# A change to a kernel

A Trainium2 kernel in raw Bass. Each change is traced through the code before it is run; then its result is given, and at the end why.

## The inputs

From the reference program:

~~~python
D_MODEL = 2048
BATCH = 1
SEQ = 256
DEPTH = 2
N_MIXERS = 4
WIDTH = D_MODEL
EPS = 1e-6
CONV_WIDTH = 31
HG_HEAD_DIM = 128
HG_HEADS = WIDTH // HG_HEAD_DIM
HG_CHUNK = 64
DA_HEAD_DIM = 128
DA_HEADS = WIDTH // (2 * DA_HEAD_DIM)
DA_V_DIM = 2 * DA_HEAD_DIM
ROPE_THETA = 500000.0
ROPE_DIM = DA_HEAD_DIM // 4
Q_BLOCK = 128
FN_GROUPS = 8
FN_GROUP_DIM = WIDTH // FN_GROUPS
N_CONV = len(range(0, DEPTH, N_MIXERS))
N_HGRN = len(range(1, DEPTH, N_MIXERS))
N_DIFF = len(range(2, DEPTH, N_MIXERS))
N_FNET = len(range(3, DEPTH, N_MIXERS))
DEPTH_2 = 1
NUM_MIXERS = 2
ATT_HEAD_DIM = 64
ATT_Q_HEADS = D_MODEL // ATT_HEAD_DIM
ATT_KV_HEADS = ATT_Q_HEADS // 8
ATT_GROUP = ATT_Q_HEADS // ATT_KV_HEADS
WINDOW = 128
ATT_BLOCK = WINDOW
ROPE_THETA_2 = 10000.0
QKV_WIDTH = (ATT_Q_HEADS + 2 * ATT_KV_HEADS) * ATT_HEAD_DIM
SSM_D_INNER = 2 * D_MODEL
SSM_HEAD_DIM = 64
SSM_HEADS = SSM_D_INNER // SSM_HEAD_DIM
SSM_GROUPS = 8
SSM_HEADS_PER_GROUP = SSM_HEADS // SSM_GROUPS
def setup_inputs(seed=0):
    out = dict(first_inputs(seed))
    for name, value in second_inputs(seed + 1).items():
        if name != "x":
            out[name + "_2"] = value
    return out
def setup_inputs(seed=0):
    import zlib
    import numpy as np
    out = dict(_drawn_inputs(seed))
    spreads = {}
    factors = {'conv_norm': 3.629,
     'conv_dw_b': 2.884,
     'conv_ln_g': 4.503,
     'conv_ln_b': 5.29,
     'hgrn_o_norm': 5.939,
     'mixer_norm_2': 8.0,
     'ffn_norm_2': 6.002,
     'attn_q_norm_2': 8.0,
     'attn_k_norm_2': 8.0,
     'attn_sinks_2': 41.104}
    for name, (base, spread) in spreads.items():
        noise = np.random.default_rng([zlib.crc32(name.encode()), seed]).standard_normal(out[name].shape)
        drawn = base * np.exp(spread * noise) if base else spread * noise
        out[name] = jnp.asarray(drawn.astype(out[name].dtype))
    for name, factor in factors.items():
        out[name] = (out[name] * factor).astype(out[name].dtype)
    return out
~~~

## The kernel

This version passes the check below. Parts that the changes do not touch are left out, as marked.

~~~python
from contextlib import ExitStack
import numpy as np
import concourse.bass as bass
from concourse import mybir
F32 = mybir.dt.float32
F32R = mybir.dt.float32r
I32 = mybir.dt.int32
ACT = mybir.ActivationFunctionType
ALU = mybir.AluOpType
AX = mybir.AxisListType
P = 128
D = 2048
S = 256
TB = S // P
KT = D // P
GC = 512
# ... lines 17 to 25 left out
HPG = GC // P
# ... lines 27 to 38 left out
ACT_TAKES = 4
# ... lines 40 to 48 left out
class Phase:
    def __init__(self, iters, per_iter, chunk0, pair0, uses0, chunks=CPG, columns=4):
# ... lines 51 to 57 left out
        self.last = {k: i for i, (k, c) in enumerate(self.seq) if c == chunks - 1}
# ... lines 59 to 69 left out
    def done(self, j, k):
        return self.base(j) + self.last[k] + 1
    def first_reads(self, k):
        return k == 0 or self.in_parts and k == self.columns
    def use(self, j, k):
        return self.uses0[self.pair(k)] + j * self.uses_per[self.pair(k)] + k // 2
    def end(self, k):
        return self.last[self.segment(k)] + 1
def phases():
    out, chunk, pair, uses = {}, 0, 0, [0, 0]
    for name, iters, per, more in (
            ("conv_ab", 4, 2, {}), ("conv_z", 1, 4, {}), ("conv_out", 1, 4, {}), ("hgrn", 4, 4, {}),
            ("hgrn_z", 1, 4, {}), ("hgrn_out", 1, 4, {}), ("kv_q", 1, 5, {}), ("att_out", 1, 8, {"chunks": CPG // 2}),
            ("gate_up", FJ, 2, {}), ("down", 1, 4, {"chunks": FCH})):
        out[name] = Phase(iters, per, chunk, pair, uses, **more)
        pair = out[name].pair(iters * per)
        chunk, uses = out[name].chunk1, out[name].uses1
    return out
def is_first(j):
    return isinstance(j, int) and j == 0
class Hooks(dict):
    def put(self, tick, step):
        self.setdefault(tick, []).append(step)
        return self
    def later(self, ticks):
        return Hooks({t - ticks: steps for t, steps in self.items() if t >= ticks})
    def with_(self, other):
        for t, steps in other.items():
            self.setdefault(t, []).extend(steps)
        return self
def build(nc, t, out):
    ph = phases()
    ctx = ExitStack()
    with ctx:
        def sb(stack, name, shape, dt=F32):
            return stack.enter_context(nc.sbuf_tensor(name, shape, dt))
        def sem(name):
            return ctx.enter_context(nc.semaphore(name))
        raw = sb(ctx, "raw", [P, SLOTS, CK, GC])
        w_hi = sb(ctx, "w_hi", [P, SLOTS, CK, GC], F32R)
        w_lo = sb(ctx, "w_lo", [P, SLOTS, CK, GC], F32R)
        x = sb(ctx, "x", [P, TB, D])
        h_hi = sb(ctx, "h_hi", [P, KT, S], F32R)
        h_lo = sb(ctx, "h_lo", [P, KT, S], F32R)
        fg = sb(ctx, "fg", [P, TB, GC])
        ident = sb(ctx, "ident", [P, P])
        feat = sb(ctx, "feat", [P, KT, ROWS])
        eps = sb(ctx, "eps", [P, 2])
        ssq = sb(ctx, "ssq", [P, TB, 4])
        rms = sb(ctx, "rms", [P, 2, TB])
        rs = sb(ctx, "rs", [P, 4, TB])
        none = sb(ctx, "none", [P, 2])
        norm0 = sb(ctx, "norm0", [P, KT])
# ... lines 123 to 128 stand in the diff
        sb(mix, "align_masks", [P, (len(LEVELS) + 2 - ACT_TAKES) * QUARTER])
        wmask = sb(mix, "wmask", [P, 3 * P])
        inv_freq = sb(mix, "inv_freq", [P, HD // 2])
        onorm = sb(mix, "onorm", [P, P])
        qkn = sb(mix, "qkn", [P, 2, HD])
        sinks = sb(mix, "sinks", [P, QH])
        posi = sb(mix, "posi", [P, TB], I32)
        lbt = sb(mix, "lbt", [P, 2, 2, KT])
        lbj = sb(mix, "lbj", [P, 2, 2, HPG])
        cs = sb(mix, "cs", [P, 2, TB, HD // 2])
        sb(mix, "align_low", [P, 40])
        conv_s = ExitStack()
        y_lo = sb(conv_s, "y_lo", [P, KT, S], F32R)
        vpad = sb(conv_s, "vpad", [P, KT, VP])
        cy = sb(conv_s, "cy", [P, KT, S])
        szt = sb(conv_s, "szt", [P, KT, S])
        atok = sb(conv_s, "atok", [P, TB, GC])
        sg = sb(conv_s, "sg", [P, TB, GC])
        xT = szt
        sq = sb(conv_s, "sq", [P, TB, GC])
        ln_std = sb(conv_s, "ln_std", [P, S])
        ln_rstd = sb(conv_s, "ln_rstd", [P, S])
        conv_s.close()
        hs = ExitStack()
        o_all = sb(hs, "o_all", [P, 4, TB, GC])
        qtok = sb(hs, "qtok", [P, TB, GC])
        aftok = sb(hs, "aftok", [P, TB, GC])
        abtok = sb(hs, "abtok", [P, TB, GC])
        vtok = sb(hs, "vtok", [P, TB, GC])
        sz = sb(hs, "sz", [P, TB, GC])
        qT = sb(hs, "qT", [P, HPG, S])
        kf = sb(hs, "kf", [P, HPG, S])
        kb = sb(hs, "kb", [P, HPG, S])
        Bc = sb(hs, "Bc", [P, HPG, S])
        Xc = sb(hs, "Xc", [P, HPG, S])
        E = sb(hs, "E", [P, 2, 2, HPG, S])
        ST = sb(hs, "ST", [P, 2, HPG, 2, P])
        SB = sb(hs, "SB", [P, HPG, 2, QUARTER])
        sb(hs, "align_blocks", [P, HPG, 2, QUARTER])
        back = sb(hs, "back", [P, 2, HPG])
        ssh = sb(hs, "ssh", [P, 3, 2 * HPG])
        powers = sb(hs, "powers", [P, 2 * HPG])
        gate_rows = (aftok, abtok, qtok, sz)
        lf_back = qtok[:, :, :].rearrange("p a (b c) -> p (a b) c", c=S)
        hs.close()
        yl2 = ExitStack()
        hy_lo = sb(yl2, "hy_lo", [P, KT, S], F32R)
        apad = sb(yl2, "apad", [P, 5, TB, GC])
        PT = sb(yl2, "PT", [P, 8, 3 * P])
        kvtok = PT[:, :, :].rearrange("p a b -> p (a b)")[:, 0:TB * GC].rearrange("p (a b) -> p a b", a=TB)
        aq = sb(yl2, "aq", [P, TB, GC])
        vrows = apad[:, 3:5, :, :].rearrange("p a b (c d) -> p (a b c) d", d=KVH * HD)
        asq = apad[:, 0, :, :]
        ar = apad[:, 1, :, :]
        kdup = apad[:, 3, :, :].rearrange("p a (b c d) -> p a b c d", b=KVH, c=2)
        kT = sb(yl2, "kT", [P, KVH, S])
        aqT = sb(yl2, "aqT", [P, 4, S])
        sm = sb(yl2, "sm", [P, 9, 4 * P])
        rot = sb(yl2, "rot", [P, 2, 4, TB, HD // 2])
        ang = sb(yl2, "ang", [P, 3, TB, HD // 2])
        posf = sb(yl2, "posf", [P, TB])
        ast = sb(yl2, "ast", [P, 9, 16])
        yl2.close()
        mix.close()
        f_hi = sb(ctx, "f_hi", [P, FKT, S], F32R)
        f_lo = sb(ctx, "f_lo", [P, FKT, S], F32R)
        fq = sb(ctx, "fq", [P, TB, GC])
        fT = sb(ctx, "fT", [P, HPG, S])
        acc = ctx.enter_context(nc.psum_tensor("acc", [P, 2, TB, GC], F32))
# ... lines 198 to 203 stand in the diff
        hi_ready, split_ready, chunk_used = sem("hi_ready"), sem("split_ready"), sem("chunk_used")
        pair_free = [sem("pair_free0"), sem("pair_free1")]
        small_in, table_in, x_in = sem("small_in"), sem("table_in"), [sem(f"x_in{k}") for k in range(4)]
        const_ready, feat_in, xT_in = sem("const_ready"), sem("feat_in"), [sem(f"xT_in{k}") for k in range(len(TURNED_PARTS))]
        first_hi, first_lo = sem("first_hi"), sem("first_lo")
        norm0_in = sem("norm0_in")
        powers_in = sem("powers_in")
        lb_diff, lb_ready = sem("lb_diff"), sem("lb_ready")
        x_done = sem("x_done")
        n_sq, n_ms, n_std, n_rstd, n_q, n_M, n_T, n_hi, n_lo = (
            sem(f"norm_{s}") for s in ("sq", "ms", "std", "rstd", "quarters", "moved", "T", "hi", "lo"))
        c_a, c_sg, c_v, c_T, c_pad, c_tap = (sem(f"conv_{s}") for s in ("a", "sg", "v", "T", "pad", "tap"))
        c_msum, c_mcopy, c_vcopy, c_vfold = (sem(f"ln_{s}") for s in ("msum", "mcopy", "vcopy", "vfold"))
        c_z, c_zT, c_zc, c_mean, c_d, c_sq, c_var, c_std, c_n, c_act, c_g, c_hi, c_lo = (
            sem(f"ln_{s}") for s in ("z", "zT", "zc", "mean", "d", "sq", "var", "std", "n", "act", "g", "hi", "lo"))
        g_raw, g_q, g_M, g_act, g_lb, g_D, g_E, g_G, g_mm, g_S = (
            sem(f"hgrn_{s}") for s in ("raw", "quarters", "moved", "act", "lb", "D", "E", "G", "mm", "S"))
        g_sb, g_K = sem("hgrn_blocks"), sem("hgrn_keys")
        g_av, g_o, g_ss, g_std, g_on, g_zr, g_z, g_y, g_yT, g_hi, g_lo = (
            sem(f"hgrn_{s}") for s in ("av", "o", "ss", "std", "on", "zr", "z", "y", "yT", "yhi", "ylo"))
        a_cs, a_ang, a_ev, a_sq, a_ss, a_std, a_rp, a_T, a_cp = (
            sem(f"att_{s}") for s in ("cs", "ang", "ev", "sq", "ss", "std", "rope", "T", "cp"))
        a_s, a_sm, a_m, a_p, a_inv, a_n, a_pt, a_o, a_hi, a_lo = (
            sem(f"att_{s}") for s in ("s", "sm", "m", "p", "inv", "n", "pt", "o", "yhi", "ylo"))
        a_rows = sem("att_rows")
        def probabilities(h):
            return sm[:, h, P:2 * P], sm[:, h, 2 * P:4 * P]
        def mixed(i):
            return T[:, :, 2 * i * QUARTER:2 * (i + 1) * QUARTER]
        def by_quarters(t, kt):
            return t[:, kt, :].rearrange("p (b a i) -> p a b i", b=TB, a=4)
        def with_sink(h):
            s = sm[:, :, :].rearrange("p a b -> p (a b)")
            return s[:, 4 * P * h + P - 1:4 * P * h + 2 * P], s[:, 4 * P * h + 2 * P:4 * P * h + 4 * P + 1]
        f_g, f_q, f_M, f_h, f_l = (sem(f"ffn_{s}") for s in ("g", "quarters", "moved", "hi", "lo"))
        out_ready, out_done, half_done = sem("out_ready"), sem("out_done"), sem("half_done")
        def by_channel(t):
            return t.rearrange("p a (b c) -> p (a b) c", c=S)
        x_quarters = (None, atok[:, :, :], sm[:, 0:2, :], aq[:, :, :])
        x_moved = (None, 2 * (by_channel(sq[:, :, :]),), 2 * (by_channel(sm[:, 2:4, :]),), (by_channel(ar), by_channel(asq)))
        def on_tensor(s):
            return 1 if s == 3 else 3
        def x_turned(s, k, q):
            if k >= on_tensor(s):
                return T[:, 2 * ((3 - k) % 2) + q // 2, (q % 2) * S:(q % 2 + 1) * S]
            return x_moved[s][k % 2][:, q, :]
        def own_block(t, a, b):
            return t[a * QUARTER:(a + 1) * QUARTER, :, :].rearrange("p t (k b i) -> p t k b i", k=HPG, b=4)[:, :, :, b, :]
        def turned_block(t, a, b):
            return t[b * QUARTER:(b + 1) * QUARTER, :, :].rearrange("p k (t a i) -> p t k a i", t=TB, a=4)[:, :, :, a, :]
        def rounded(ap):
            return ap.bitcast(F32)
        def flat(ap):
            return ap.rearrange("p a b -> p (a b)")
# ... lines 258 to 265 left out
        def _(sp):
# ... lines 267 to 276 left out
            def stream(name, j, source, hooks=None):
                base = ph[name].base(j)
                for i, (k, c) in enumerate(ph[name].seq):
# ... lines 280 to 430 left out
        def _(pe):
            def transposes(dst, src, done):
# ... lines 433 to 436 left out
                last.then_inc(done, 1)
# ... lines 438 to 455 left out
            def stream(name, j, hi, lo, hooks=None, need=None):
                p = ph[name]
                base = p.base(j)
                for i, (k, c) in enumerate(p.seq):
# ... lines 460 to 504 left out
                pe.wait_ge(c_v, j + 1)
                if not is_first(j):
                    pe.wait_ge(c_pad, 2 * j)
                transposes(T01, atok, c_T)
            def ab(j):
                if is_first(j):
                    stream("conv_ab", j, h_hi, h_lo, None, normed(0))
                else:
                    stream("conv_ab", j, h_hi, h_lo, Hooks().put((0.5, 1, 4)[j - 1], lambda: v_turn(j - 1)))
            for j in range(4):
                ab(j)
            def z_turn(k):
                pe.wait_ge(c_z, k + 1)
                if k == 0:
                    pe.wait_ge(c_pad, 8)
                else:
                    pe.wait_ge(c_zc, 2 * k)
                transposes(T01, sg, c_zT)
            def quarter(i):
                return slice(i * QUARTER, (i + 1) * QUARTER)
            def mean(q0, q1):
                pe.wait_ge(c_tap, q1 * GROUP_TAPS)
                for kt in range(4 * q0, 4 * q1):
                    last = nc.tensor.matmul(T[quarter(kt % 4), 3, 0:S], ones[:, 0:QUARTER], cy[:, kt, :], start=kt < 4, stop=kt >= KT - 4)
                last.then_inc(c_msum, 1)
            def fold_mean():
                pe.wait_ge(c_mcopy, 1)
                nc.tensor.matmul(T[:, 3, 0:S], ones[:, :], ln_std[:, :], start=True, stop=True).then_inc(c_mean, 1)
            def variance(q):
                pe.wait_ge(c_sq, q + 1)
                for i in range(4):
                    last = nc.tensor.matmul(T[quarter(i), 2, 0:S], ones[:, 0:QUARTER],
                                            (atok, fg, sq)[q % 3].rearrange("p a (b c) -> p (a b) c", c=S)[:, i, :],
                                            start=q == 0, stop=q == 3)
                last.then_inc(c_var, 1)
            def fold_variance():
                pe.wait_ge(c_vcopy, 1)
                nc.tensor.matmul(T[:, 2, 0:S], ones[:, :], ln_rstd[:, :], start=True, stop=True).then_inc(c_vfold, 1)
            at = Hooks().put(4, lambda: v_turn(3))
            for k in range(3):
                at.put(8 * k + 12, lambda k=k: z_turn(k))
            at.put(14, lambda: mean(0, 3)).put(23, lambda: mean(3, 4)).put(23.5, fold_mean)
            for q in range(4):
                at.put((25, 26, 26.5, 27)[q], lambda q=q: variance(q))
            at.put(27.5, fold_variance)
            stream("conv_z", 0, h_hi, h_lo, at)
            stream("conv_out", 0, y_hi, y_lo, Hooks().put(1, lambda: z_turn(3)),
                   lambda c: pe.wait_ge(c_lo, c + 1))
            def level(j, s):
                pe.wait_ge(g_G, 9 * j + s + 1)
                if s == 0:
                    pe.wait_ge(g_M, 3 * j + 3)
# ... lines 557 to 563 stand in the diff
                            last = nc.tensor.matmul(T[:, h // 2, (h % 2) * S + b * P:(h % 2) * S + b * P + P],
                                                    e[:, 0, h, b * P:(b + 1) * P], e[:, 1, h, (1 - b) * P:(2 - b) * P],
                                                    start=True, stop=True)
                            continue
                        n = HB if s == 2 else QUARTER
                        for i in range(P // n):
                            at = b * P + i * n
                            to = b * P + (i ^ 1) * n if s in (2, 3) else at
# ... lines 572 to 578 stand in the diff
                    v = lambda s: vtok[:, s, h * P:(h + 1) * P]
                    for tb in range(TB):
                        o = T[:, tb, h * P:(h + 1) * P]
                        nc.tensor.matmul(o, ST[:, 1, h, tb, :], v(tb), start=True, stop=False)
                        last = nc.tensor.matmul(o, ST[:, 0, h, 1 - tb, :], v(1 - tb), start=False, stop=True)
# ... lines 584 to 591 stand in the diff
                    stream("hgrn", j, h_hi, h_lo, x_turn("conv_out", 1, (c_zc, 8)).later(32), normed(1))
                else:
                    stream("hgrn", j, h_hi, h_lo, process(j - 1))
            for j in range(4):
                qaai(j)
            def gated_turn(k):
                pe.wait_ge(g_y, k + 1)
                if k < 2:
                    pe.wait_ge(*((g_o, 8) if k else (g_S, 36)))
                else:
                    pe.wait_ge(g_lo, 2 * (k - 1))
                transposes(gate_banks(k), gate_rows[k], g_yT)
            at = process(3)
            for k in range(4):
                at.put(GATE_AT[k], lambda k=k: gated_turn(k))
            stream("hgrn_z", 0, h_hi, h_lo, at)
            stream("hgrn_out", 0, y_hi, hy_lo, at.later(32),
                   lambda c: pe.wait_ge(g_lo, 2 * (c // 2 + 1)))
            def k_turn():
                pe.wait_ge(a_rp, 1)
                for h in range(KVH):
                    for tb in range(TB):
                        last = nc.tensor.transpose(T[:, h // 2, (h % 2) * S + tb * P:(h % 2) * S + tb * P + P],
                                                   kdup[:, tb, h, :, :].rearrange("p a b -> p (a b)"), ident[:, :])
                last.then_inc(a_T, 1)
            def q_turn(g):
                pe.wait_ge(a_rp, g + 2)
                pe.wait_ge(a_cp, 2)
                if g:
                    pe.wait_ge(a_sm, 8 * g)
                if g > 1:
                    pe.wait_ge(a_lo, 4 * (g - 1))
                transposes(T01, ar, a_T)
            def scores(g, half):
                pe.wait_ge(a_cp, 2 * (g + 2))
                if half:
                    pe.wait_ge(a_sm, 8 * g + 4)
                for h in range(4 * half, 4 * half + 4, 2):
                    heads = [(a, slice(HD * (a % 2), HD * (a % 2) + HD)) for a in (h, h + 1)]
                    for a, r in heads:
                        nc.tensor.matmul(T[:, a % 4, 0:P], aqT[r, a // 2, 0:P], kT[r, g, 0:P], start=True, stop=True)
                    for a, r in heads:
                        nc.tensor.matmul(T[:, a % 4, P:3 * P], aqT[r, a // 2, P:S], kT[r, g, :], start=True,
                                         stop=True).then_inc(a_s, 1)
            def mix_v(g):
                pe.wait_ge(a_rows, 1)
                pe.wait_ge(a_pt, 4 * g + 4)
                pe.wait_ge(a_sm, 8 * (min(g + 1, 3) + 1))
                if g:
                    pe.wait_ge(a_lo, 4 * g)
                for tb in range(TB):
                    for step in range(5):
# ... lines 644 to 673 left out
        def _(act):
# ... lines 675 to 686 left out
            def evacuate(name, j, k, norm, dst, func=ACT.Copy, done=None):
                act.wait_ge(n_rstd, norm + 1)
                act.wait_ge(chunk_used, ph[name].done(j, k))
                for tb in range(TB):
                    A(dst[:, tb, :], acc[:, ph[name].pair(k), tb, :], func, scale=rs[:, norm, tb:tb + 1]).then_inc(pair_free[ph[name].pair(k)], 1)
                nc.scalar.drain().then_inc(done, 1)
            def first_x_hi(c):
                for k, (a, b) in enumerate(TURNED_PARTS):
# ... lines 695 to 772 left out
            def ln_square(q):
# ... lines 774 to 776 left out
                A(flat((atok, fg, sq)[q % 3]), flat(cy[:, 4 * q:4 * q + 4, :]), ACT.Square).then_inc(c_sq, 1)
# ... lines 778 to 797 left out
            for k in range(3):
                at.put(8 * k + 10, lambda k=k: z_out(k))
            for q in range(4):
                at.put(27 + q // 2, lambda q=q: ln_square(q))
            at.put(26, mean_copy).put(30, variance_copy).put(30, ln_root)
            for k in range(3):
                at.put(8 * k + 15, lambda k=k: z_copy(k))
            stream("conv_z", 0, at)
            at = Hooks().put(0, lambda: ln_act(0)).put(3, lambda: z_out(3)).put(5, lambda: z_copy(3))
            for u in range(8):
                if u < 7:
                    at.put(u, lambda u=u: ln_act(u + 1))
                at.put(u + 1, lambda u=u: ln_hi(u))
            stream("conv_out", 0, at.with_(x_norm("conv_out", 1)))
            def raw_out(j, k, dst):
                if not is_first(j):
                    if k < 2:
                        act.wait_ge(g_M, 3 * (j - 1) + k + 2)
                    elif k == 3:
                        act.wait_ge(g_av, j)
                evacuate("hgrn", j, k, 1, dst, ACT.Copy, g_raw)
            def gates(j, d):
                act.wait_ge(g_M, 3 * j + 1 + d)
                if d == 1:
                    act.wait_ge(g_q, 3 * j + 3)
                s = Bc[:, :, :] if d == 0 else lf_back
                a = (kf, kb)[d][:, :, :]
                A(flat(s), flat(a), ACT.Sigmoid)
                A(flat(a), flat(a), ACT.Sigmoid, scale=-1.0).then_inc(g_act, 1)
            def ln_f(j, d):
                act.wait_ge(g_lb, j + 1)
                act.wait_ge(g_act, 6 * j + 2)
                s = Bc[:, :, :] if d == 0 else lf_back
                for h in range(HPG):
                    last = A(s[:, h, :], s[:, h, :], ACT.Ln, scale=lbj[:, d, 1, h:h + 1], bias=lbj[:, d, 0, h:h + 1])
                last.then_inc(g_act, 1)
            def ln_k(j, d):
                act.wait_ge(g_G, 9 * j + 1)
                k = (kf, kb)[d]
                for h in range(HPG):
                    last = A(k[:, h, :], k[:, h, :], ACT.Ln, scale=lbj[:, d, 1, h:h + 1], bias=eps[:, 1:2])
                last.then_inc(g_act, 1)
            def cross_keys(j):
                act.wait_ge(g_D, 15 * j + 1)
                for h in range(HPG):
                    A(E[:, 0, 0, h, 0:P], kf[:, h, 0:P], ACT.Exp, bias=Bc[:, h, P - 1:P])
                    A(E[:, 0, 0, h, P:S], kb[:, h, P:S], ACT.Exp, bias=back[:, 1, h:h + 1])
            def cross_queries(j):
                for h in range(HPG):
                    A(E[:, 0, 1, h, 0:P], Xc[:, h, 0:P], ACT.Exp, scale=-1.0, bias=Xc[:, h, P:P + 1])
                    last = A(E[:, 0, 1, h, P:S], Bc[:, h, P:S], ACT.Exp, bias=back[:, 0, h:h + 1])
                last.then_inc(g_E, 1)
# ... lines 850 to 856 stand in the diff
                if s == 0:
                    A(SB[:, :, :, :].rearrange("p a b c -> p (a b c)"), T[:, 2, 0:S], ACT.Copy).then_inc(g_S, 1)
                    return
                if s == 1:
                    if not is_first(j):
                        act.wait_ge(g_av, j)
                    A(ST[:, 0, :, :, :].rearrange("p a b c -> p (a b c)"), flat(T01), ACT.Copy).then_inc(g_S, 1)
                    return
                c = LEVELS[s - 2]
                ps = T[:, 2 + s % 2, 0:2 * HPG * c].rearrange("p (a c) -> p a c", c=c)
                for i in range(P // c):
                    r, o = slice(i * c, (i + 1) * c), (i ^ 1) * c
                    last = A(ST[r, 1, :, :, o:o + c].rearrange("p a b c -> p (a b) c"), ps[r, :, :], ACT.Copy)
                last.then_inc(g_S, 1)
            def blocks(j):
                act.wait_ge(g_S, 9 * j + 9)
                for i in range(4):
                    r = slice(i * QUARTER, (i + 1) * QUARTER)
                    last = A(ST[r, 1, :, :, r].rearrange("p a b c -> p (a b) c"),
                             SB[r, :, :, :].rearrange("p a b c -> p (a b) c"), ACT.Copy)
                last.then_inc(g_sb, 1)
            def o_out(j):
                act.wait_ge(g_av, j + 1)
                A(flat(E[:, 1, 0, :, :]), flat(T01), ACT.Copy).then_inc(g_o, 1)
                A(flat(E[:, 1, 1, :, :]), flat(T01), ACT.Square).then_inc(g_o, 1)
            def process(j):
                at = Hooks().put(1, lambda: gates(j, 0)).put(5, lambda: gates(j, 1))
                for d in range(2):
                    at.put(6 + d, lambda d=d: ln_f(j, d)).put(8 + d, lambda d=d: ln_k(j, d))
                at.put(11, lambda: take(j, 0)).put(12, lambda: cross_keys(j)).put(13, lambda: cross_queries(j))
                for s in range(1, 9):
# ... lines 888 to 894 stand in the diff
            def qaai(j):
                at = x_norm("conv_out", 1).later(32) if is_first(j) else Hooks().put(3, lambda: raw_out(j - 1, 3, vtok)).with_(process(j - 1)).with_(rest(j - 2))
                for k, dst in enumerate((aftok, abtok, qtok)):
                    at.put(8 * k + 10, lambda k=k, dst=dst: raw_out(j, k, dst))
                stream("hgrn", j, at)
            qaai(0)
            qaai(1)
            with act.Fori(2, 4) as j:
                qaai(j)
            def hz_out(k):
                act.wait_ge(g_M, 12)
                evacuate("hgrn_z", 0, k, 1, gate_rows[k], ACT.Silu if k == 3 else ACT.Copy, g_zr)
            def hz_silu(k):
                A(flat(gate_rows[k][:, :, :]), flat(gate_rows[k][:, :, :]), ACT.Silu).then_inc(g_z, 1)
            def hz_hi(k):
                act.wait_ge(g_yT, k + 1)
                for b in range(2):
                    A(flat(y_hi[:, 4 * k + 2 * b:4 * k + 2 * b + 2, :]), gate_banks(k)[:, b, :], ACT.Copy).then_inc(g_hi, 1)
            at = Hooks().put(3, lambda: raw_out(3, 3, vtok)).with_(process(3)).with_(rest(2))
            for k in range(4):
                at.put(8 * k + 10, lambda k=k: hz_out(k)).put(GATE_AT[k] + 3, lambda k=k: hz_hi(k))
                if k < 3:
                    at.put(28 + k, lambda k=k: hz_silu(k))
            stream("hgrn_z", 0, at)
            def sines():
                act.wait_ge(a_ang, 1)
                A(cs[:, 0, :, :].rearrange("p a b -> p (a b)"), ang[:, 0, :, :].rearrange("p a b -> p (a b)"), ACT.Sin)
                A(cs[:, 1, :, :].rearrange("p a b -> p (a b)"), ang[:, 1, :, :].rearrange("p a b -> p (a b)"), ACT.Sin).then_inc(a_cs, 1)
            stream("hgrn_out", 0, at.later(32).with_(x_norm("hgrn_out", 2)).put(16, sines))
            def q_out(g):
                if g >= 0:
                    act.wait_ge(a_rp, g + 1)
                evacuate("kv_q", 0, g + 1, 2, kvtok if g < 0 else aq, ACT.Copy, a_ev)
            def q_squares(g):
                if g >= 0:
                    act.wait_ge(a_ss, g + 1)
                w = KVH * HD if g < 0 else GC
                A(asq[:, :, 0:w], (kvtok if g < 0 else aq)[:, :, 0:w], ACT.Square).then_inc(a_sq, 1)
            def k_std():
                act.wait_ge(a_ss, 1)
                A(ast[:, 1, 0:2 * KVH], ast[:, 0, 0:2 * KVH], ACT.Sqrt, scale=1.0 / HD, bias=eps[:, 0:1]).then_inc(a_std, 1)
                A(ast[:, 5, 0:1], eps[:, 0:1], ACT.Exp)
            def qk_copy(g):
                act.wait_ge(a_T, g + 2)
                dst = kT if g < 0 else aqT
                for b in range(2):
                    A(flat(dst[:, 2 * b:2 * b + 2, :]), T[:, b, :], ACT.Copy).then_inc(a_cp, 1)
            def exps(g, i):
                act.wait_ge(a_m, 2 * g + i // 2 + 1)
                for h in (2 * i, 2 * i + 1):
                    for tb, s in enumerate(with_sink(h)):
                        k = 8 * tb + h
# ... lines 947 to 983 left out
        def _(dve):
# ... lines 985 to 1003 left out
            def low(dst, src, hi, done):
                TT(dst, src, rounded(hi), ALU.subtract).then_inc(done, 1)
# ... lines 1006 to 1020 left out
            def residual(name, k):
# ... lines 1022 to 1025 left out
                else:
                    dve.wait_ge(chunk_used, ph[name].done(0, seg))
                for tb in range(TB):
                    if ends and tb:
                        settle().then_inc(out_ready, 1)
                        dve.wait_ge(chunk_used, ph[name].done(0, seg))
# ... lines 1032 to 1034 left out
            def first_part(name, k):
                dve.wait_ge(chunk_used, ph[name].done(0, k))
# ... lines 1037 to 1077 left out
            def bounds_in():
                dve.wait_ge(feat_in, 16)
                for d, (r0, r1) in enumerate(((R_F0, R_F1), (R_B0, R_B1))):
# ... lines 1081 to 1123 left out
                if u < 6:
                    at.put(u, lambda u=u: ln_scale(u + 2))
                at.put(u + 1, lambda u=u: ln_lo(u))
            dve.wait_ge(split_ready, ph["conv_out"].chunk0)
            stream("conv_out", 0, at.with_(x_norm("conv_out", 1)))
            dve.wait_ge(lb_ready, 2)
            V.tensor_scalar(lbt[:, :, 0, :], lbt[:, :, 0, :], LN_MIN, None, ALU.max)
            settle()
            dve.wait_ge(table_in, 16 * 8)
            def bounds_of(j):
                if not is_first(j):
                    dve.wait_ge(g_act, 6 * j)
                V.tensor_copy(lbj[:, :, :, :], lbt[:, :, :, bass.ds(4 * j, 4)]).then_inc(g_lb, 1)
            def diagonal(j):
                dve.wait_ge(g_lb, j + 1)
                dve.wait_ge(g_act, 6 * j + 2)
                for h in range(HPG):
                    V.tensor_scalar(E[:, 1, 1, h, :], kf[:, h, :], lbj[:, 0, 1, h:h + 1], None, ALU.mult)
                settle()
                for h in range(HPG):
                    last = STT(out=E[:, 1, 1, h, :], in0=kb[:, h, :], scalar=lbj[:, 1, 1, h:h + 1],
                               in1=E[:, 1, 1, h, :], op0=ALU.mult, op1=ALU.add)
                last.then_inc(g_G, 1)
            def scan_f(j):
                dve.wait_ge(g_act, 6 * j + 3)
                for h in range(HPG):
                    V.tensor_tensor_scan(Bc[:, h, :], Bc[:, h, :], Bc[:, h, :], 0.0, ALU.add, ALU.bypass)
            def scan_b(j):
                dve.wait_ge(g_act, 6 * j + 4)
                lf = lf_back
                for h in range(HPG):
                    V.tensor_tensor_scan(Xc[:, h, 1:S], lf[:, h, 0:S - 1], lf[:, h, 0:S - 1], 0.0, ALU.add, ALU.bypass)
                V.memset(Xc[:, :, 0:1], 0.0)
                settle()
            def keys(j, d):
                dve.wait_ge(g_act, 6 * j + 5 + d)
                if d == 0:
                    TT(kf[:, :, :], kf[:, :, :], Bc[:, :, :], ALU.subtract)
                else:
                    TT(kb[:, :, :], kb[:, :, :], Xc[:, :, :], ALU.add)
                    V.tensor_scalar(back[:, 0, :], Bc[:, :, P - 1], -1.0, None, ALU.mult)
                    V.tensor_scalar(back[:, 1, :], Xc[:, :, P], -1.0, None, ALU.mult)
                    settle().then_inc(g_D, 1)
            def halves(a, c):
                v = a.rearrange("p h (b two c) -> p (h b) two c", two=2, c=c)
                return v[:, :, 0, :], v[:, :, 1, :]
            def bounds(c):
                n = HPG * S // (2 * c)
                f = halves(Bc[:, :, :], c)[0][:, :, c - 1:c]
                b = halves(Xc[:, :, :], c)[1][:, :, 0:1]
                return f.to_broadcast([P, n, c]), b.to_broadcast([P, n, c])
# ... lines 1175 to 1182 stand in the diff
                kl, kr = halves(kf[:, :, :], c)[0], halves(kb[:, :, :], c)[1]
                gl, gr = halves(e[:, 0, :, :], c)
                ql, qr = halves(e[:, 1, :, :], c)
                TT(ql, rb, bl, ALU.subtract)
                TT(qr, fr, rf, ALU.subtract).then_inc(g_D, 1)
# ... lines 1188 to 1194 stand in the diff
                TT(e[:, 1, :, :], e[:, 1, :, :], qT[:, :, :], ALU.mult).then_inc(g_G, 1)
            def take(j, s):
                settle()
                if s == ACT_TAKES:
                    dve.wait_ge(g_S, 9 * j + s)
                dve.wait_ge(g_mm, 9 * j + s + 1)
                V.memset(none[:, :], 0.0)
                V.copy_predicated(SB[:, :, :, :].rearrange("p a b c -> p (a b) c"),
                                  lmask[:, s - ACT_TAKES, :].unsqueeze(1).to_broadcast([P, 8, QUARTER]),
                                  T[:, 2 + s % 2, 0:S].rearrange("p (a c) -> p a c", c=QUARTER)).then_inc(g_S, 1)
            def o_norm(j):
                dve.wait_ge(g_o, 2 * (j + 1))
                V.tensor_reduce(ssh[:, 0, :], E[:, 1, 1, :, :].rearrange("p a (b c) -> p (a b) c", c=P), AX.X, ALU.add)
                settle()
                V.tensor_scalar(ssh[:, 1, :], ssh[:, 0, :], 1.0 / P, EPS, ALU.mult, ALU.add).then_inc(g_ss, 1)
            def o_scale(j):
                dve.wait_ge(g_std, j + 1)
                e = E[:, 1, 0, :, :].rearrange("p a (b c) -> p (a b) c", c=P)
                TT(e, e, ssh[:, 2, :].unsqueeze(2).to_broadcast([P, 8, P]), ALU.mult)
                settle()
                TT(o_all[:, bass.ds(j, 1), :, :].rearrange("p z a (b c) -> p (z a b) c", c=P), e,
                   onorm[:, :].unsqueeze(1).to_broadcast([P, 8, P]), ALU.mult).then_inc(g_on, 1)
            def process(j, scale_later=0):
# ... lines 1218 to 1229 stand in the diff
            def quarters(j, i):
                dst, src = ((sz, aftok), (aftok, abtok), (abtok, qtok))[i]
                dve.wait_ge(g_raw, 4 * j + i + 1)
                if i == 0 and not is_first(j):
                    dve.wait_ge(g_M, 3 * j - 2)
                for tb in range(TB):
                    V.transpose(dst[:, tb, :], src[:, tb, :])
                settle().then_inc(g_q, 1)
            def qaai(j):
                at = x_norm("conv_out", 1).later(32) if is_first(j) else process(j - 1).with_(rest(j - 2))
                for i in range(3):
                    at.put((28, 30, 31)[i], lambda i=i: quarters(j, i))
                stream("hgrn", j, at)
            qaai(0)
            qaai(1)
            with dve.Fori(2, 4) as j:
                qaai(j)
            def gate(k):
                dve.wait_ge(g_on, k + 1)
                dve.wait_ge(*((g_zr, 4) if k == 3 else (g_z, k + 1)))
                TT(gate_rows[k][:, :, :], gate_rows[k][:, :, :], o_all[:, k, :, :], ALU.mult).then_inc(g_y, 1)
            def z_lo(k):
                for b in range(2):
                    dve.wait_ge(g_hi, 2 * k + b + 1)
                    kk = slice(4 * k + 2 * b, 4 * k + 2 * b + 2)
                    low(flat(hy_lo[:, kk, :]), gate_banks(k)[:, b, :], flat(y_hi[:, kk, :]), g_lo)
            at = Hooks().put(32, lambda: z_lo(0)).with_(process(3, 1)).with_(rest(2))
            for k in range(4):
                at.put((29, 30, 31, 35)[k], lambda k=k: gate(k))
                if k:
                    at.put(GATE_AT[k] + 4, lambda k=k: z_lo(k))
            stream("hgrn_z", 0, at)
            def angles():
                V.tensor_copy(posf[:, :], posi[:, :])
                settle()
                for tb in range(TB):
                    V.tensor_scalar(ang[:, 2, tb, :], inv_freq[:, :], posf[:, tb:tb + 1], None, ALU.mult)
                settle()
                a2 = ang[:, 2, :, :].rearrange("p a b -> p (a b)")
                c1 = 6.28125
                c2 = float(np.float32(TWO_PI - c1).view(np.uint32).__and__(np.uint32(0xFFFFF000)).view(np.float32))
                c3 = TWO_PI - c1 - c2
                magic = 1.5 * 2.0 ** 23
                for i, shift in enumerate((np.pi / 2, 0.0)):
                    a = ang[:, i, :, :].rearrange("p a b -> p (a b)")
                    turns = cs[:, i, :, :].rearrange("p a b -> p (a b)")
                    V.tensor_scalar(turns, a2, 1 / TWO_PI, shift / TWO_PI, ALU.mult, ALU.add)
                    settle()
                    V.tensor_scalar(turns, turns, magic, None, ALU.add)
                    settle()
                    V.tensor_scalar(turns, turns, magic, None, ALU.subtract)
# ... lines 1281 to 1291 left out
            def rotations():
# ... lines 1293 to 1295 left out
                for w in range(2):
                    for i, (f, half) in enumerate(((0, 0), (0, 1), (1, 1), (1, 0))):
# ... lines 1298 to 1347 left out
            def masked(g, half):
# ... lines 1349 to 1351 left out
                for h in range(4 * half, 4 * half + 4):
                    dve.wait_ge(a_s, 8 * g + h + 1)
                    for tb, s in enumerate(probabilities(h)):
# ... lines 1355 to 1397 left out
            def u_out(j):
                dve.wait_ge(f_g, j + 1)
                dve.wait_ge(chunk_used, ph["gate_up"].done(j, 1))
# ... lines 1401 to 1426 left out
def constants():
    i = np.arange(P)
    k, q = i[:, None] % QUARTER, i[None, :QUARTER]
    levels = np.stack([(k // (2 * c) == q // (2 * c)) & (k // c != q // c) for c in LEVELS[ACT_TAKES - 2:]], 1).astype(np.int32)
# ... lines 1431 to 1459 left out
~~~

## The check

Each version is built for the chip and then run in the instruction-level simulator with its race detector on. The run must end, and the outputs must be finite and agree with the reference within bounds. A version can fail by a data race, a semaphore race, a deadlock, NaN or inf, wrong values, a read of memory that it has not written, or a refusal by the build. The simulator fills memory that was never written with NaN and refuses most reads of bytes that still belong to an earlier tile. The race detector takes semaphore waits and drains, with what follows from them, as order. Queue order serves between TensorE's matmuls and transposes, except in the row-tile case below; on another engine it does not order a compute instruction's write after an earlier compute instruction's read, whatever the distance. It also counts as data races, when nothing orders them, two engines on one PSUM bank and 32-partition quadrant, reads included; two matmuls from different row tiles of one tiling mode into one bank and quadrant; and two Pool instructions in which different Q7 cores both read or both write the same 16 partitions, the cores being counted from each operand's start partition. A wait on an engine's compute instruction covers its earlier compute instructions. Most reads of SBUF or PSUM bytes last written under another tensor's name are refused, padding included.

## Change 1, to the kernel above

~~~diff
--- before.py
+++ after.py
@@ -123,6 +123,9 @@
         halves = sb(ctx, "halves", [P, 16])
         sb(ctx, "align_turned", [P, 24])
         mix = ExitStack()
+        more_s = ExitStack()
+        E_more = sb(more_s, "E_more", [P, 2, 2, HPG, S])
+        more_s.close()
         y_hi = sb(mix, "y_hi", [P, KT, S], F32R)
         ones = sb(mix, "ones", [P, P])
         lmask = sb(mix, "lmask", [P, len(LEVELS) + 2 - ACT_TAKES, QUARTER], I32)
@@ -198,6 +201,9 @@
         T = ctx.enter_context(nc.psum_tensor("T", [P, 4, 512], F32))
         T01 = T[:, 0:2, :]
         T23 = T[:, 2:4, :]
+        def operands(s):
+            b = (s - 1) % 4 if s else 1
+            return (E_more if b >= 2 else E)[:, b % 2, :, :, :]
         def gate_banks(k):
             return T01 if k % 2 else T23
         raw_in = [sem(f"raw_in{s}") for s in range(SLOTS)]
@@ -557,7 +563,7 @@
                 if s >= 2:
                     pe.wait_ge(g_K, 7 * j + s - 1)
                     pe.wait_ge(g_S, 9 * j + s - 1)
-                e = E[:, (s + 1) % 2, :, :, :]
+                e = operands(s)
                 for h in range(HPG):
                     for b in range(2):
                         if s == 1:
@@ -572,7 +578,8 @@
                             g, q = (e[:, 1, h, at:at + n], qT[:, h, to:to + n]) if s == 0 else (e[:, 0, h, at:at + n], e[:, 1, h, to:to + n])
                             last = nc.tensor.matmul(T[i * n:(i + 1) * n, 2 + s % 2, (2 * h + b) * n:(2 * h + b + 1) * n],
                                                     g, q, start=True, stop=True)
-                last.then_inc(g_mm, 1)
+                if s != 2:
+                    last.then_inc(g_mm, 2 if s == 1 else 1)
             def av(j):
                 pe.wait_ge(g_sb, j + 1)
                 for h in range(HPG):
@@ -584,8 +591,8 @@
                 last.then_inc(g_av, 1)
             def process(j):
                 at = Hooks().put(8, lambda: level(j, 0))
-                for s in range(1, 9):
-                    at.put(13 if s == 1 else 10 + 2 * s, lambda s=s: level(j, s))
+                for k, s in enumerate((2, 1, 3, 4, 5, 6, 7, 8)):
+                    at.put(14 + 4 * (k // 2), lambda s=s: level(j, s))
                 return at.put(28, lambda: av(j))
             def qaai(j):
                 if is_first(j):
@@ -850,7 +857,7 @@
             def exp(j, s):
                 for i, done in ((1, g_E), (0, g_K)):
                     act.wait_ge(g_D, 15 * j + 2 * s - 1 - i)
-                    e = flat(E[:, (s + 1) % 2, i, :, :])
+                    e = flat(operands(s)[:, i, :, :])
                     A(e, e, ACT.Exp).then_inc(done, 1)
             def take(j, s):
                 act.wait_ge(g_mm, 9 * j + s + 1)
@@ -888,7 +895,7 @@
                     if s > 1:
                         at.put(14 if s == 2 else 11 + 2 * s, lambda s=s: exp(j, s))
                     if s < ACT_TAKES:
-                        at.put(13 + 2 * s, lambda s=s: take(j, s))
+                        at.put((17, 17, 20)[s - 1], lambda s=s: take(j, s))
                 return at.put(29, lambda: blocks(j)).put(31, lambda: o_out(j))
             def rest(j):
                 return Hooks() if isinstance(j, int) and j < 0 else process(j).later(32)
@@ -1175,8 +1182,8 @@
             def width(s):
                 return LEVELS[s - 2]
             def diffs(j, s):
-                e = E[:, (s + 1) % 2, :, :, :]
-                dve.wait_ge(g_mm, 9 * j + s - 1)
+                e = operands(s)
+                dve.wait_ge(g_mm, 9 * j + max(1, s - 3))
                 c = width(s)
                 rf, rb = bounds(c)
                 fr, bl = halves(Bc[:, :, :], c)[1], halves(Xc[:, :, :], c)[0]
@@ -1188,7 +1195,7 @@
                 TT(gl, rf, kl, ALU.add)
                 TT(gr, kr, rb, ALU.subtract).then_inc(g_D, 1)
             def weigh(j, s):
-                e = E[:, (s + 1) % 2, :, :, :]
+                e = operands(s)
                 dve.wait_ge(g_E, 8 * j + s)
                 if s == 1:
                     dve.wait_ge(g_M, 3 * j + 3)
@@ -1218,12 +1225,13 @@
                 at = Hooks().put(2, lambda: bounds_of(j)).put(6, lambda: diagonal(j)).put(8, lambda: scan_f(j)).put(9, lambda: scan_b(j))
                 at.put(10, lambda: keys(j, 0)).put(11, lambda: keys(j, 1)).put(12, lambda: diffs(j, 2))
                 for s in range(1, 9):
-                    if s > ACT_TAKES:
-                        at.put(11 + 2 * s, lambda s=s: take(j, s - 1))
+                    if s > ACT_TAKES and s % 2:
+                        for done in range(max(ACT_TAKES, s - 2), s):
+                            at.put(11 + 2 * s, lambda done=done: take(j, done))
                     at.put(11 + 2 * s, lambda s=s: weigh(j, s))
                     if 2 <= s < 8:
                         at.put(12 + 2 * s, lambda s=s: diffs(j, s + 1))
-                at.put(29, lambda: take(j, 8))
+                at.put(29, lambda: take(j, 7)).put(29, lambda: take(j, 8))
                 return at.put(32, lambda: o_norm(j)).put(33 + scale_later, lambda: o_scale(j))
             def rest(j):
                 return Hooks() if isinstance(j, int) and j < 0 else process(j).later(32)
~~~

### Trace

1. The hunks in order.
- A new SBUF tensor `E_more` [P,2,2,HPG,S] is allocated and closed before `mix` opens.
- `operands(s)` picks one of four buffers.
- PE `level` uses `operands(s)`. Level 2 no longer increments `g_mm`, and level 1 adds 2.
- PE hooks become levels (2,1), (3,4), (5,6), (7,8) at ticks 14, 18, 22, 26.
- ACT `exp` uses `operands(s)`. ACT takes 1, 2, 3 go to ticks 17, 17, 20.
- DVE `diffs` and `weigh` use `operands(s)`, and `diffs` waits for `9 * j + max(1, s - 3)`.
- DVE takes are grouped: 4 at tick 21; 5 and 6 at 25; 7 and 8 at 29.

2. Where does `E_more` lie? HPG = 4, so it is 2·2·4·256·4 = 16384 bytes per partition. `more_s.close()` frees it, and the next allocation, `y_hi` [P,16,256], is also 16384 bytes. The two therefore share bytes, as `conv_s` and `hs` share theirs. The peak does not grow, since `mix` always holds those bytes.

3. Is `y_hi` live while `E_more` is used? It is read by the `conv_out` stream and later by `hgrn_out`, which reads values written by `hz_hi`. The first `E_more` write is `diffs(0, 3)` on DVE.
- PE: that write follows `dve.wait_ge(g_mm, 1)`, met by level 0 of j=0. Level 0 comes after all `conv_out` matmuls on PE, and a wait on an engine's compute instruction covers its earlier compute instructions.
- DVE: its own `ln_lo` reads of `y_hi` are followed by `settle()` after `lb_ready`.
- ACT: its writes of `y_hi` come before `ln_lo`, which must consume them, and before PE's `c_lo` wait.
The start of the overlap is ordered.

4. Is the end of the overlap ordered? `hz_hi(0)` waits `g_yT` 1, from `gated_turn(0)`, which waits `(g_S, 36)`. Since 9·4 = 36, take 8 of j=3 is done, and it waited `g_mm` 36, so level 8 has read `E_more`. DVE's `weigh` and ACT's `exp` reached PE earlier through `g_G` and `g_K`. Later `hz_hi` calls follow on `g_yT`. Each block of `y_hi` is rewritten under its own name before `z_lo` and `hgrn_out` read it (`g_hi`, then `g_lo`). No read under a foreign name appears.

5. Is `E_more` fully written before it is read? `diffs` writes `gl`, `gr`, `ql`, `qr`, the left and right halves of both planes of `operands(s)`. `exp` runs in place after `g_D` 15j+2s-2 and 15j+2s-1, then `weigh` multiplies plane 1. All 2·HPG·S elements are covered.

6. Buffer map by s: 0→E[1], 1→E[0], 2→E[1], 3→M[0], 4→M[1], 5→E[0], 6→E[1], 7→M[0], 8→M[1]. `diagonal` writes E[:,1,1], matching level 0's key `e[:,1]`. `cross_keys` and `cross_queries` write E[:,0], matching level 1.

7. `g_mm` within one j: level 0 gives 9j+1; level 2 adds nothing; level 1 gives 9j+3; levels 3 to 8 give 9j+4 to 9j+9. The total remains nine. Can take 1 (9j+2) pass early? The value jumps from +1 to +3 when level 1 completes, and matmuls complete in program order, so level 2 is done too. Take 2 (9j+3) is met by the same increment.

8. Is an increment of 2 on a matmul legal? The Trainium skill's overview page says DMA semaphores step by 16 and compute semaphores by 1. That reads as a convention beside the DMA rule, and no printed line or message shows a refusal of a 2. It stays as a residual risk of a build refusal.

9. Buffer reuse in `diffs`:
- s=2 waits 9j+1, so level 0 has read E[1].
- s=3 and s=4 wait 9j+1, past 9j-1 and 9j, where levels 7 and 8 of j-1 ended.
- s=5 waits 9j+2, met at 9j+3, so level 1 has left E[0].
- s=6 waits 9j+3, so level 2 has left E[1].
- s=7 waits 9j+4 (level 3) and s=8 waits 9j+5 (level 4).
Earlier DVE and ACT accesses of each buffer precede the matmul that met the wait, through `g_G` and `g_K`. `cross_keys(j+1)` overwrites E[0], last read by level 5 of j. `o_out` overwrites E[1], last read by level 6, and follows `g_av`.

10. PSUM banks. Level 2 writes bank 2 after `g_S` 9j+1 (take 0). Level 3 writes bank 3 after 9j+2. Level 4 writes bank 2 after 9j+3 (take 2). Level 5 writes bank 3 after 9j+4 (take 3). Level 6 needs take 4, level 7 take 5 and level 8 take 6. Level 1 writes T01; ACT's `o_out(j-1)` read it before `cross_queries(j)`, whose `g_E` leads through `weigh(1)` to level 1's `g_G` wait. Every level contracts over all 128 partitions, so row tiles do not differ.

11. Does `g_S` keep its meaning? ACT takes run 0, 1, 2, 3: at tick 17, take 1 is put before take 2. Take 4 on DVE waits 9j+4 before its increment, and takes 5 to 8 follow in order. `range(max(4,3),5)` gives 4; for s=7, `range(5,7)` gives 5, 6; tick 29 gives 7, 8. Each take occurs once. `settle()` opens each DVE take, so successive `copy_predicated` writes to `SB` are separated.

12. Deadlock by ticks:
- PE 14 needs `weigh(2)` at DVE 15, which needs `exp(2)` at ACT 14. Level 2 stood at 14 before.
- ACT 17 (takes 1, 2, then `exp(3)`) waits for PE 14; the old take 2 at 17 waited for the same.
- PE 18: level 3 needs `weigh(3)` (DVE 17) and take 1 (ACT 17); level 4 needs `weigh(4)` (DVE 19), `exp(4)` (ACT 19) and take 2.
- ACT 20, take 3, needs level 3, which is issued before level 4's waits.
- DVE 21, take 4, needs level 4 and take 3. Neither depends on DVE 21.
- PE 22: level 5 needs `weigh(5)` (DVE 21); level 6 needs `weigh(6)` (DVE 23) and take 4 (DVE 21).
- DVE 25, takes 5 and 6, needs PE 22. PE 26: level 7 needs take 5, level 8 needs take 6 and `weigh(8)` at DVE 27.
- DVE 29 needs PE 26, ACT 29 `blocks` needs DVE 29, and `av` at PE 28 needs `g_sb`.
The chain is acyclic. `SLOTS` is left out, but the largest lead required, DVE or ACT one tick past PE for levels 2, 4, 6, 8 and `av`, is the old lead.

13. Loop trips: j = 0 and 1 are unrolled, 2 and 3 run in `Fori`, and process(3) runs in `hgrn_z`. All new waits are affine in j and all buffer choices are static in s, so a middle trip repeats the counts of steps 7 to 11.

14. Forecast. No unordered access, cycle or wrong count was found. The riskiest new access is `E_more` over `y_hi`, closed by `dve.wait_ge(g_mm, ...)` at the start and `(g_S, 36)` in `gated_turn` at the end. The remaining doubts are the matmul increment of 2 and left-out waits on `g_mm`. The version is expected to pass.

Verdict before the run: it passes the check (chance of passing: 84 in 100).

### Result

The version passed the check. It also gave the right result on a Trainium2 chip.

## Why change 1 passed

A near version read memory that it had not written, or went out of bounds:

~~~text
RuntimeError: Attempt to read data for sbuf tensor E_more (id: 23) accessed memory that's potentially conflicting with
  - y_hi (line 105, 
~~~

From that version to this one:

~~~diff
--- before.py
+++ after.py
@@ -203,5 +203,5 @@
         T23 = T[:, 2:4, :]
         def operands(s):
-            b = (s - 1) % 4
+            b = (s - 1) % 4 if s else 1
             return (E_more if b >= 2 else E)[:, b % 2, :, :, :]
         def gate_banks(k):
~~~

Level 0 is the easiest place to break. `diagonal` was left alone and still writes its product into `E[:, 1, 1, h, :]`, while the `level` code now takes its operand from `operands(s)` and reads `e[:, 1, h, at:at + n]` when `s == 0`. The line that keeps these on the same bytes is `b = (s - 1) % 4 if s else 1`: for s = 0 it gives b = 1, hence `E[:, 1]`, and its plane 1 is what `diagonal` wrote.

The near version lacked `if s else 1`. There (0 - 1) % 4 = 3 selects `E_more[:, 1]`, which `diagonal` never writes. At j = 0 level 0 comes before any `E_more` write: `diffs(0, 3)`, the first, waits for `g_mm` 1, which level 0 itself raises. The bytes were last written as `y_hi`, whose 16384 bytes lie where `E_more` was freed, so the message reports a read of `E_more` conflicting with `y_hi`. The message names both tensors; that the reader was level 0's matmul is likely, from the one differing line. The rule is the check's: most reads of bytes last written under another tensor's name are refused.

For s = 3, 4, 7 and 8, `diffs` writes all four half planes before `exp` and the matmuls read them.

The trace in hindsight. The forecast was right. Step 6 decided it: it maps 0→E[1] and matches that with `diagonal`, the exact point where the near version failed. Step 5 closes the written-first question for the levels that `diffs` fills, and step 14 names the `E_more`/`y_hi` overlap as the riskiest access.

Step 13 is false for PE: "j = 0 and 1 are unrolled, 2 and 3 run in `Fori`" holds on ACT and DVE, but PE has `for j in range(4):` followed by `qaai(j)`, so all four trips are unrolled there.

The result settles step 8's doubt: the matmul increment of 2 built and ran, on the chip too. Step 12 left `SLOTS` unseen and argued from the old lead; the run ended without deadlock. The doubt about left-out `g_mm` waits is also settled for this version.

To carry over. When a buffer choice is moved into a modular index function, evaluate it for the special first index and compare the result with the buffer that an unchanged writer still names directly.
